# A change to a kernel

A Trainium2 kernel in raw Bass. Each change is traced through the code before it is run; then its result is given, and at the end why.

## The inputs

From the reference program:

~~~python
D_MODEL = 1024
BATCH = 1
SEQ = 512
DEPTH = 1
D_A = 512
HEAD_DIM_A = 128
N_HEADS_A = D_A // HEAD_DIM_A
CHUNK_A = 64
N_HEADS_B = 8
HEAD_DIM_B = 64
D_B = N_HEADS_B * HEAD_DIM_B
IDX_HEADS = 8
IDX_DIM = 64
TOPK_MAX = 256
Q_BLOCK = 128
N_BUCKETS = 32
MAX_DISTANCE = 128
ALPHA = (2 * DEPTH) ** 0.25
BETA = (8 * DEPTH) ** -0.25
LN_EPS = 1e-5
RMS_EPS = 1e-6
SPLITS = [D_A, D_A, D_A, D_A, D_B, D_B, D_B, D_B, IDX_HEADS * IDX_DIM, IDX_DIM, IDX_HEADS, D_MODEL, D_MODEL]
N_IN = sum(SPLITS)
kernel_name = "hgrn2_dsa_gated_hybrid_deepnorm"
_drawn_inputs = setup_inputs
def setup_inputs(seed: int = 0) -> dict:
    key = jax.random.key(seed)
    ks = jax.random.split(key, 12)
    f32 = jnp.float32
    x = jax.random.normal(ks[0], (BATCH, SEQ, D_MODEL), f32)
    w_in = jax.random.normal(ks[1], (DEPTH, D_MODEL, N_IN), f32) * D_MODEL ** -0.5
    b_in = jax.random.normal(ks[2], (DEPTH, N_IN), f32) * 0.02
    w_up_a = jax.random.normal(ks[3], (DEPTH, D_A, D_MODEL), f32) * (D_A ** -0.5) * BETA
    w_up_b = jax.random.normal(ks[4], (DEPTH, D_B, D_MODEL), f32) * (D_B ** -0.5) * BETA
    w_out = jax.random.normal(ks[5], (DEPTH, D_MODEL, D_MODEL), f32) * (D_MODEL ** -0.5) * BETA
    lb_logits = jax.random.normal(ks[6], (DEPTH, D_A), f32) * 0.5
    norm_a_g = 1.0 + 0.02 * jax.random.normal(ks[7], (DEPTH, D_A), f32)
    rel_bias = jax.random.normal(ks[8], (N_BUCKETS, N_HEADS_B), f32) * 0.5
    ln_g = 1.0 + 0.02 * jax.random.normal(ks[9], (DEPTH, D_MODEL), f32)
    ln_b = 0.02 * jax.random.normal(ks[10], (DEPTH, D_MODEL), f32)
    return {"x": x, "w_in": w_in, "b_in": b_in, "w_up_a": w_up_a, "w_up_b": w_up_b, "w_out": w_out,
            "lb_logits": lb_logits, "norm_a_g": norm_a_g, "rel_bias": rel_bias, "ln_g": ln_g, "ln_b": ln_b}
def setup_inputs(seed=0):
    import zlib
    import numpy as np
    out = dict(_drawn_inputs(seed))
    spreads = {}
    factors = {'b_in': 8.0,
     'w_up_b': 2.876,
     'norm_a_g': 8.0,
     'rel_bias': 8.0,
     'ln_g': 2.845,
     'ln_b': 2.92}
    for name, (base, spread) in spreads.items():
        noise = np.random.default_rng([zlib.crc32(name.encode()), seed]).standard_normal(out[name].shape)
        drawn = base * np.exp(spread * noise) if base else spread * noise
        out[name] = __import__('jax').numpy.asarray(drawn.astype(out[name].dtype))
    for name, factor in factors.items():
        out[name] = (out[name] * factor).astype(out[name].dtype)
    return out
~~~

## The kernel

This version passes the check below. Parts that the changes do not touch are left out, as marked.

~~~python
from contextlib import ExitStack
import numpy as np
import concourse.bass as bass
from concourse import mybir
F32 = mybir.dt.float32
F32R = mybir.dt.float32r
I32 = mybir.dt.int32
ALU = mybir.AluOpType
ACT = mybir.ActivationFunctionType
P = 128
D_MODEL, SEQ, DEPTH = 1024, 512, 1
D_A = D_B = 512
HEADS_A, HEADS_B, HEADS_I = 4, 8, 8
# ... lines 14 to 17 left out
KT = D_MODEL // P
TB = SEQ // P
UW = 256
QSCALE = 64 ** -0.5
# ... lines 22 to 31 left out
NMAIN = len(UNITS)
PAIRS = KT // 2
# ... lines 34 to 39 left out
STARTS = [sum(QUARTERS[:u]) for u in range(NMAIN + 1)]
# ... lines 41 to 49 left out
WKI = 64 + HEADS_I
W_ROWS = [n for n in UNITS[1:] if n[0] != "t"] + ["b12"] + ["out_" + n for n in OUT_BLOCKS]
NPROJ = [sum(n != "kiwi" and n not in VI_BLOCKS and not n.startswith("up") for n in UNITS[:u]) for u in range(NMAIN + 1)]
# ... lines 53 to 62 left out
LO_FROM = {24: 79}
SLOTS = {21: 2, **{u: (u + 1) % 2 for u in range(22, NMAIN)}}
Q_DOTS = 4 * 3
Q_ITEM = [(50, 61)[i // 16] + 4 * (i % 16 // 2) // 3 for i in range(len(ITEMS))]
Q_ATTEND = [Q_ITEM[4 * (i // 4) + 3] + 3 for i in range(len(ITEMS))]
Q_GROUP = [Q_ATTEND[4 * n + 3] + 1 for n in range(len(GROUPS))]
Q_PREP = (70, 74)
# ... lines 70 to 76 stand in the diff
OUT_HI_AT = {107: ((0, 0), (0, 1)), 108: ((1, 0),), 109: ((1, 1),), 118: ((2, 0), (2, 1))}
OUT_LO_AT = {107: 0, 108: 1, 118: 2}
OUT_SUMS = {"t1": ("b12", "b11"), "t2": ("b22", "t1"), "t3": ("b12", "b22"), "t4": ("b21", "t2")}
VI_SUMS_AT = {12: "t1", 16: "t3", 20: "t2", 27: "t4"}
Q_SUMS = {75: "t1", 78: "t3", 81: "t2", 92: "t4"}
X_SUMS = 4
X_OF = {"t1": 0, "t2": 1, "t3": 2, "b22": 3}
X_SUM_AT = {8: 0, 9: 1, 10: 2, 11: 3}
X_HI_AT = {13: 0, 25: 1, 26: 2, 27: 3}
X_LO_AT = {15: 0, 26: 1, 28: 2, 30: 3}
# ... lines 87 to 92 stand in the diff
def topk_rounds():
    plan = {}
    for b, first, per in ((1, 20, 1.25), (2, 31, 1.2), (3, 43, 1.15)):
        for r in range(ROUNDS):
            plan.setdefault(first + int(r / per), []).append((b, r))
    return plan
def hybrid_kernel(nc, x_t, x_tok, w_units, w_kiwi, b_cols, b_ia, b_vb, lb_cols, g_cols, rel_bias,
                  ln_g, ln_b, one_hot, ident, causal, tree_masks, out):
    with ExitStack() as ctx:
        def sb(name, shape, dt=F32, stack=ctx):
            return stack.enter_context(nc.sbuf_tensor(name, shape, dt))
        def sem(name):
            return ctx.enter_context(nc.semaphore(name))
        sb("align", [P, (ALIGNED - DMA_SCRATCH - CONST_BYTES) // 4])
        x_hi, x_lo = (sb(n, [P, KT, SEQ], F32R) for n in ("x_hi", "x_lo"))
        w_raw = sb("w_raw", [P, 2, KT * UW])
        w_parts, x_raw, gate_a, s_hi = [], [], [], []
        for n in ("hi", "lo"):
            with ExitStack() as s:
                w_parts.append(sb(f"w_{n}", [P, 3, KT, UW], F32R, s))
            with ExitStack() as s:
                sb(f"two_slots_{n}", [P, 2 * KT * UW], stack=s)
                with ExitStack() as s2:
                    x_raw.append(sb(f"x_raw_{n}", [P, KT // 2, SEQ], stack=s2))
                with ExitStack() as s2:
                    gate_a.append(sb(f"gate_a_{n}", [P, KT // 2, SEQ], stack=s2))
# ... lines 119 to 123 left out
            sb(f"over_{n}", [P, 3 * KT * UW])
# ... lines 125 to 128 left out
        with ExitStack() as s:
# ... lines 130 to 136 left out
            wi_t = score[TB - 1][64:WKI, :]
# ... lines 138 to 143 left out
            with ExitStack() as s2:
                kiwi_raw = sb("kiwi_raw", [P, KT, WKI], stack=s2)
                kiwi_hi, kiwi_lo = (sb(n, [P, KT, WKI], F32R, s2) for n in ("kiwi_hi", "kiwi_lo"))
# ... lines 147 to 176 left out
        with ExitStack() as s:
            with ExitStack() as s2:
                w_late = sb("w_late", [P, 2, PAIRS, SEQ], F32R, s2)
                y_sb = sb("y_sb", [P, TB, D_MODEL], stack=s2)
# ... lines 181 to 202 left out
        with ExitStack() as s:
            ln_gb = sb("ln_gb", [P, 2, D_MODEL], stack=s)
        sb("over_2", [P, 2 * D_MODEL])
# ... lines 206 to 220 left out
        bias = sb("bias", [P, 2 * NMAIN])
# ... lines 222 to 229 left out
        stats, aggr, rstd = sb("stats", [P, TB, 2, 6]), sb("aggr", [P, TB, 2]), sb("rstd", [P, TB, 4])
# ... lines 231 to 242 left out
        t5_row = nc.dram_tensor("t5_row", [HEADS_B, T5W], F32).ap()
        x_in = [sem(f"x_in{k}") for k in range(KT)]
        w_in = [[sem(f"w_in{j}_{a}") for a in range(2)] for j in range(2)]
        first_in = [sem(f"first_in{j}") for j in range(len(FIRST))]
        early_in = sem("early_in")
        kiwi_hi_done, kiwi_lo_done, first_hi_done, first_lo_done = (
# ... lines 249 to 255 stand in the diff
        res_in = [sem(f"res_in{t}") for t in range(TB)]
        y_out = sem("y_out")
        table_full, table_done = sem("table_full"), sem("table_done")
        pool_set, qk_hi_done = sem("pool_set"), sem("qk_hi_done")
        q_twice = [[sem(f"q_twice{g}_{i}") for i in range(2)] for g in range(2)]
        lb_step, lb_exp, lb_log, dve_step = (sem(n) for n in ("lb_step", "lb_exp", "lb_log", "dve_step"))
# ... lines 262 to 293 left out
        y_full, y_aggr = sem("y_full"), sem("y_aggr")
        ln_log, ln_rstd, ln_shift = sem("ln_log"), sem("ln_rstd"), sem("ln_shift")
        ln_scaled, ln_mult = sem("ln_scaled"), sem("ln_mult")
        y_done = [sem("y_done_dve"), sem("y_done_pool")]
        rounds = topk_rounds()
        def unit_width(u):
            return WKI if u < NMAIN and UNITS[u] == "kiwi" else UW
        def raw(u):
            return kiwi_raw if u == 0 else w_raw[:, u % 2, :].rearrange("p (k n) -> p k n", k=KT)
        def slot(u):
            return SLOTS.get(u, u % 2)
# ... lines 305 to 310 stand in the diff
            return x_raw[k // 4][:, k % 4, :]
        def gate_tiles(n, count):
            return gate_a[n // 4][:, n % 4:n % 4 + count, :]
        def split_target(u, kiwi, over_x, ring):
            if u == 0:
                return kiwi
            return ring[:, slot(u), :, :]
# ... lines 318 to 328 left out
        def wait_lo(eng, u, n):
            if u == 0:
                eng.wait_ge(kiwi_lo_done, n)
            elif u == 1:
                eng.wait_ge(first_lo_done, len(FIRST))
            elif u in LO_DVE:
                eng.wait_ge(lo_dve, 4 * LO_DVE.index(u) + n)
            else:
# ... lines 337 to 343 stand in the diff
            eng.wait_ge(proj_out[i], NPROJ[UNITS.index(name)] + 1)
        def wait_block_out(eng, name, i):
            eng.wait_ge(block_out[i], VI_BLOCKS.index(name) + 1)
        def wait_log_out(eng, idx):
            eng.wait_ge(log_out[idx % 2], idx // 2 + 1)
        def wait_turn_out(eng, idx):
# ... lines 350 to 361 left out
        def rows(h):
            return slice(64 * (h % 2), 64 * (h % 2) + 64)
# ... lines 364 to 371 left out
        def queries(b):
            return slice(b * P, b * P + P)
# ... lines 374 to 379 left out
        def flat(ap):
            return ap.rearrange("p a t -> p (a t)")
# ... lines 382 to 422 left out
        def unit_source(u):
            if UNITS[u] in OUT_SUMS:
                return flat(vi_sums[UNITS[u]])
# ... lines 426 to 432 left out
        def vi_stationary(name, j, i):
            c = slice(i * P, i * P + P)
            if name in ("b11", "b21", "t4"):
                k = {"b11": 0, "b21": PAIRS, "t4": PAIRS}[name] + j
                c = slice(HALF + i * P, HALF + i * P + P) if name == "t4" else c
# ... lines 438 to 443 left out
            eng.wait_ge(out_lo, 4 * n + pieces)
        def wait_out_hi(eng, n, half):
            eng.wait_ge(out_hi, 2 * n + half + 1)
        def wait_y_full(eng, name, i):
            eng.wait_ge(y_full, OUT_ORDER.index((OUT_WEIGHTS.index(name), i)) + 1)
        def wait_y_done(eng, t, half):
# ... lines 450 to 455 stand in the diff
        def m_columns(m):
            return slice(0, SEQ if m % 2 else HALF)
        def row_source(t, half):
            return ((c11_bank, c12_bank), (c21_bank, m6_bank))[t // 2][half][t % 2][:]
        def out_stationary(name, j, i):
            c = slice(i * P, i * P + P)
            if name in ("b11", "b21", "t4"):
                odd = {"b11": 0, "b21": 1, "t4": 1}[name]
                c = slice(HALF + i * P, HALF + i * P + P) if name == "t4" else c
# ... lines 465 to 472 left out
        def merged_at(q):
            return next((2 * int(UNITS[u][2]) + i for u, i in leaving(q) if UNITS[u].startswith("up")), None)
        def level_distance(engine, p, lv):
            h = LEVELS[lv]
            c = groups(flat(cum[:, 2 * p:2 * p + 2, :]), h)
# ... lines 478 to 484 left out
        def _(sp):
            def load_half(u, a):
                c = slice(a * KT // 2 * UW, (a + 1) * KT // 2 * UW)
                if UNITS[u] in OUT_SUMS and a == 0:
                    sp.wait_ge(sum_done[UNITS[u]], 16)
                sp.dma_start(w_raw[:, u % 2, c], unit_source(u)[:, c]).then_inc(w_in[u % 2][a], 16)
            def both_halves(g):
                for i in range(2):
                    wait_proj_out(sp, f"qb{g}", i)
                    for h in (4 * g + 2 * i, 4 * g + 2 * i + 1):
                        for tile in (q_hi(h), q_lo(h)):
                            sp.dma_start(tile[rows(h + 1), :].bitcast(F32), tile[rows(h), :].bitcast(F32)).then_inc(q_twice[g][i], 16)
            for k in range(KT):
                sp.dma_start(x_tile(k), x_t[:, k, :]).then_inc(x_in[k], 16)
                for j in first_piece(k):
# ... lines 500 to 506 stand in the diff
                sp.dma_start(vi_sums[name], vi_block(OUT_SUMS[name][0])).then_inc(vi_begun[name], 16)
            def load_out(name):
                if name in OUT_SUMS:
                    sp.wait_ge(sum_done[name], 32)
                sp.dma_start(out_raw(name), out_block(name)).then_inc(out_in[name], 16)
            for u in range(2, NMAIN):
                if UNITS[u] == "qa0":
                    for name, (first, _) in OUT_SUMS.items():
                        sp.dma_start(out_sums[name], out_block(first)).then_inc(sum_begun, 16)
                if UNITS[u] == "up2":
                    sp.wait_ge(o_lo_done, 4)
                    load_out("b11")
                    load_out("b21")
                if u >= 3:
                    wait_lo(sp, u - 2, 4)
                for a in range(2):
                    load_half(u, a)
                if u == 3:
                    for dst, src in ((lb[:, 0, :], lb_cols), (g_a[:], g_cols), (causal_sb[:], causal),
                                     (masks_sb[:], tree_masks), (bias_ia[:], b_ia.partition_broadcast(P)),
                                     (bias_vb[:], b_vb.partition_broadcast(P))):
                        sp.dma_start(dst, src).then_inc(consts_in, 16)
# ... lines 529 to 531 left out
                if u == 5:
                    sp.wait_ge(table_done, 1)
                    sp.dma_start(t5_row, table[:]).then_inc(row_out, 16)
# ... lines 535 to 540 left out
                if u == 8:
                    sp.wait_ge(row_out, 16)
                    slid = bass.AP(t5_row.tensor, t5_row.offset, [[1, P], [T5W, HEADS_B], [1, 2 * P]])
                    sp.dma_start(t5_turned[:], slid).then_inc(t5_in, 16)
            sp.wait_ge(recur_done, HEADS_A)
            sp.dma_start(ln_gb[:, 0, :], ln_g.partition_broadcast(P)).then_inc(ln_in, 16)
            sp.dma_start(ln_gb[:, 1, :], ln_b.partition_broadcast(P)).then_inc(ln_in, 16)
            wait_out_lo(sp, 0, 4)
            load_out("t2")
            wait_lo(sp, UNITS.index("up2"), 4)
            load_out("b22")
            wait_lo(sp, UNITS.index("up3"), 4)
            load_out("t3")
            wait_out_lo(sp, 2, 4)
            load_out("t4")
            sp.wait_ge(part_done, parts(UNITS.index("up3"), 1))
            for t in range(TB):
# ... lines 558 to 567 stand in the diff
                nc.tensor.matmul(dst, a_hi, b_hi, start=first, stop=False)
                nc.tensor.matmul(dst, a_hi, b_lo, start=False, stop=False)
                return nc.tensor.matmul(dst, a_lo, b_hi, start=False, stop=last)
            def wait_piece(u, k):
                if k % 2 == 0:
                    wait_lo(pe, u, k // 2 + 1)
            def wait_bank(u, i):
                if NPROJ[u]:
                    pe.wait_ge(proj_out[i], NPROJ[u])
            def quarter_f(u, i, j):
                if j == 0:
                    wait_bank(u, i)
                c = slice(i * P, i * P + P)
                for k in range(4 * j, 4 * j + 4):
                    if i == 0:
                        wait_piece(u, k)
                    mm = split_product(proj_bank[i][:], w_hi[:, slot(u), k, c], w_lo[:, slot(u), k, c],
                                       x_hi[:, k, :], x_lo[:, k, :], k == 0, k == KT - 1)
                if j == 1:
                    mm.then_inc(part_done, 1)
# ... lines 588 to 594 stand in the diff
                    nc.tensor.matmul(dst, kiwi_lo[:, k, :], x_hi[:, k, :], start=False, stop=False)
                    pe.wait_ge(x_lo_done, k + 1)
                    return nc.tensor.matmul(dst, kiwi_hi[:, k, :], x_lo[:, k, :], start=False, stop=last)
                def first_qi(i, k):
                    c, dst = slice(i * P, i * P + P), proj_bank[i][:]
                    if i == 0:
                        for j in first_piece(k):
# ... lines 602 to 607 left out
                    return nc.tensor.matmul(dst, w_lo[:, 1, k, c], x_hi[:, k, :], start=False, stop=(k == KT - 1))
                for k in range(KT // 2):
# ... lines 610 to 612 left out
                for k in range(KT // 2, KT):
                    done = kiwi(k)
                    if k < KT - 1:
                        first_qi(0, k)
                done.then_inc(part_done, 1)
                first_qi(0, KT - 1).then_inc(part_done, 1)
                for k in range(KT // 2, KT):
                    done = first_qi(1, k)
                done.then_inc(part_done, 1)
            def quarter_block(u, i):
# ... lines 623 to 630 left out
                first = name != "t4"
# ... lines 632 to 636 left out
                for j in range(PAIRS):
# ... lines 638 to 640 left out
                    nc.tensor.matmul(dst, a_hi, b_hi[:, j, :], start=first and j == 0, stop=False,
# ... lines 642 to 646 left out
            def turn_wi():
                pe.wait_ge(wi_done, 1)
                pe.wait_ge(early_in, 32)
                for t in range(TB):
                    mm = nc.tensor.transpose(turn_bank[0][:, t * HEADS_I:(t + 1) * HEADS_I], wi_t[:, queries(t)],
                                             id_sb[64:WKI, 64:WKI])
                pe.wait_ge(table_in, 32)
                nc.tensor.matmul(turn_bank[0][0:HEADS_B, P:P + T5W], rel_sb[:], hot_sb[:], start=True,
                                 stop=True).then_inc(wi_turned, 1)
            def quarter_up(u, i, j):
# ... lines 657 to 667 left out
                c = slice(i * P, i * P + P)
# ... lines 669 to 763 left out
            def diagonal(p):
# ... lines 765 to 768 left out
                for a in range(2):
                    for t in range(TB):
                        c = (a * TB + t) * 32
                        for i in range(0, P, 32):
                            block = slice(t * P + i, t * P + i + 32)
# ... lines 774 to 813 left out
            def side(q):
# ... lines 815 to 825 left out
                for p in range(2):
                    if q == Q_TREE[p] + DIAG_AT:
# ... lines 828 to 830 left out
                for p in range(2):
                    if q == Q_TREE[p] + FAR_AT:
# ... lines 833 to 842 left out
            for u, name in list(enumerate(UNITS))[2:]:
# ... lines 844 to 852 left out
            for n, i in OUT_ORDER:
                name = OUT_WEIGHTS[n]
                bank, (b_hi, b_lo) = out_banks[name][i], out_weights(n)
                first = name in ("b11", "t1", "t2")
# ... lines 857 to 862 left out
                elif name == "t2":
                    pe.wait_ge(mix_done, KT)
                    pe.wait_ge(up_out[1], 2 * KT // 4)
# ... lines 866 to 871 left out
                for j in range(PAIRS):
# ... lines 873 to 879 left out
                    nc.tensor.matmul(bank[:], a_hi, b_hi[:, j, :], start=first and j == 0, stop=False,
# ... lines 881 to 886 left out
        def _(act):
            def round_tiles(u, k, done):
                nc.scalar.activation(split_target(u, kiwi_hi, x_hi, w_hi)[:, k, :], raw(u)[:, k, :],
                                     ACT.Copy).then_inc(done, 1)
            def split_first(j):
                act.wait_ge(first_in[j], 16)
                round_tiles(1, slice(*FIRST[j]), first_hi_done)
            def split_hi(u, a):
# ... lines 895 to 897 left out
                round_tiles(u, slice(4 * a, 4 * a + 4), hi_done)
# ... lines 899 to 901 left out
            def leave_bank(u, i):
# ... lines 903 to 909 left out
                func, b_col = ACT.Identity, bias[:, c:c + 1]
                if kind == "ki":
                    nc.scalar.activation(k_hi2[0:64, :], kiwi_bank[0:64, :], ACT.Identity,
                                         bias=bias[0:64, c:c + 1]).then_inc(k_hi_done, 1)
                    nc.scalar.activation(wi_t, kiwi_bank[64:WKI, :], ACT.Identity,
                                         bias=bias[64:WKI, c:c + 1]).then_inc(wi_done, 1)
                    return
                elif kind == "qi":
                    for h in (2 * tile, 2 * tile + 1):
                        nc.scalar.activation(q_hl[rows(h), h, :], proj_bank[i][rows(h), :], ACT.Identity,
                                             bias=bias[rows(h), c:c + 1]).then_inc(q_hi_done, 1)
                    return
                elif kind in ("qb", "kb"):
                    if name == "kb0" and i == 0:
                        act.wait_ge(t5_done, 2)
                    for h in (2 * tile, 2 * tile + 1):
                        nc.scalar.activation((q_hi if kind == "qb" else k_hl)(h)[rows(h), :], proj_bank[i][rows(h), :],
                                             ACT.Identity, bias=bias[rows(h), c:c + 1]).then_inc(qk_hi_done, 1)
                    return
                elif kind in ("zb", "za"):
                    n = (0 if kind == "zb" else HEADS_B // 2) + 2 * int(name[2]) + i
                    if n == 0:
                        act.wait_ge(x_lo_done, KT)
                        act.wait_ge(s_raw_done, X_SUMS)
                    nc.scalar.activation(gate_tiles(n, 1)[:, 0, :], proj_bank[i][:], ACT.Sigmoid, bias=b_col).then_inc(z_sig, 1)
# ... lines 935 to 955 left out
                nc.scalar.activation(dst, proj_bank[i][:], func, bias=b_col).then_inc(proj_out[i], 1)
            def relu(i):
# ... lines 958 to 962 left out
                nc.scalar.activation(relus[:, i % 2, 0:n], log_bank[i % 2][:, 0:n], ACT.Relu,
                                     scale=QSCALE).then_inc(log_out[i % 2], 1)
            def softmax_exp(i):
# ... lines 966 to 970 left out
                nc.scalar.activation(prob[:, i % 4, 0:n], prob[:, i % 4, 0:n], ACT.Exp,
                                     bias=nmax[:, i % 4:i % 4 + 1], scale=-1.0,
                                     accum_out=prob_sum[:, i % 4:i % 4 + 1]).then_inc(exp_done, 1)
            def normalise(i):
                act.wait_ge(rcp_done, i // 2 + 1)
                n = (ITEMS[i][0] + 1) * P
                nc.scalar.activation(prob[:, i % 4, 0:n], prob[:, i % 4, 0:n], ACT.Copy,
                                     scale=prob_rcp[:, i % 4:i % 4 + 1]).then_inc(norm_done, 1)
            def forget(p, n):
# ... lines 980 to 983 left out
                if n == 0:
                    if p == 0:
                        act.wait_ge(lb_step, 4)
                        nc.scalar.activation(lb[:, 6, :], lb[:, 5, :], ACT.Ln, bias=1.0, scale=-1.0).then_inc(lb_log, 1)
                    nc.scalar.activation(d[:, 0, :], d[:, 0, :], ACT.Exp).then_inc(f_act, 1)
                elif n == 1:
                    nc.scalar.activation(d[:, 0, :], d[:, 0, :], ACT.Ln, bias=1.0).then_inc(f_act, 1)
                elif n == 2:
                    nc.scalar.activation(d[:, 1, :], d[:, 1, :], ACT.Exp, scale=-1.0).then_inc(f_act, 1)
                elif n == 3:
                    act.wait_ge(lb_log, 1)
                    for a in range(2):
                        c = slice(a * SEQ, a * SEQ + SEQ)
                        nc.scalar.activation(d[:, 1, c], d[:, 1, c], ACT.Ln, bias=1.0,
                                             scale=lb[:, 5, 2 * p + a:2 * p + a + 1]).then_inc(f_act, 1)
                else:
                    for a in range(2):
                        nc.scalar.activation(k_a[:, 2 * p + a, :], log_sig[:, 1, a * SEQ:a * SEQ + SEQ], ACT.Exp,
                                             bias=lb[:, 6, 2 * p + a:2 * p + a + 1]).then_inc(k_done, 1)
# ... lines 1003 to 1018 left out
            def level_factors(p, lv):
# ... lines 1020 to 1025 left out
                nc.scalar.activation(v[:, :, 0:h], v[:, :, 0:h], ACT.Exp, scale=-1.0).then_inc(fac_done, 1)
            def tree_copy(p, n):
# ... lines 1028 to 1043 left out
                elif kind == "lv":
                    h = LEVELS[m]
                    for row, col in ((0, 0), (64, 32)):
                        keys = slice(row, row + h)
# ... lines 1048 to 1081 left out
            def inverse_rms(h):
                i = len(ITEMS) + h
                act.wait_ge(turn_full, i + 1)
                nc.scalar.activation(square[:, h % 2, :], turn_bank[i % 2][:], ACT.Ln,
                                     bias=eps[:, 0:1]).then_inc(turn_out[i % 2], 1)
                wait_turn_out(act, i)
                nc.scalar.activation(square[:, h % 2, :], square[:, h % 2, :], ACT.Exp,
                                     scale=-0.5).then_inc(rms_done, 1)
# ... lines 1090 to 1100 left out
            def split_out_hi(n, half):
# ... lines 1102 to 1112 left out
                k = slice(2 * half, 2 * half + 2)
# ... lines 1114 to 1120 left out
            def root(t):
                act.wait_ge(y_aggr, t + 1)
                nc.scalar.activation(rstd[:, t, 0:1], aggr[:, t, 1:2], ACT.Ln, bias=eps[:, 1:2]).then_inc(ln_log, 1)
                act.wait_ge(ln_log, t + 1)
                nc.scalar.activation(rstd[:, t, 1:2], rstd[:, t, 0:1], ACT.Exp, scale=-0.5).then_inc(ln_rstd, 1)
            def shifted(t):
                return sum(bool(halves) for halves in ON_POOL[:t])
            def shift(t):
                nc.scalar.activation(rstd[:, t, 2:3], aggr[:, t, 0:1], ACT.Copy, scale=-1.0).then_inc(ln_shift, 1)
                act.wait_ge(ln_rstd, t + 1)
                act.wait_ge(ln_shift, 2 * shifted(t) + 1)
                nc.scalar.activation(rstd[:, t, 3:4], rstd[:, t, 2:3], ACT.Copy,
                                     scale=rstd[:, t, 1:2]).then_inc(ln_shift, 1)
                act.wait_ge(ln_shift, 2 * shifted(t) + 2)
            def scale_rows(t, half):
                c = slice(half * 512, half * 512 + 512)
                nc.scalar.activation(y_sb[:, t, c], row_source(t, half), ACT.Identity, bias=rstd[:, t, 3:4],
                                     scale=rstd[:, t, 1:2]).then_inc(ln_scaled, 1)
            def side(q):
# ... lines 1140 to 1166 left out
                for p in range(2):
                    if q == Q_TREE[p] + FAR_AT:
# ... lines 1169 to 1172 left out
                for p in range(2):
                    if q == Q_TREE[p] + 8:
                        expand(p)
                for h in range(HEADS_A):
                    if q == Q_TREE[h // 2] + 9:
                        squares(h)
# ... lines 1179 to 1189 stand in the diff
            act.dma_start(hot_sb[:], one_hot).then_inc(table_in, 16)
            act.wait_ge(pool_set, 1)
            nc.scalar.activation(ones_r[:], ones_sb[:], ACT.Copy).then_inc(ones_done, 1)
            for q in range(NQ):
                for u, i in leaving(q):
                    leave_bank(u, i)
# ... lines 1196 to 1219 left out
                if Q_MERGE <= q < Q_MERGE + 4:
                    j = q - Q_MERGE
                    act.wait_ge(branch_a, HEADS_A)
                    if j == 0:
# ... lines 1224 to 1226 left out
                        for n in range(2):
                            nc.scalar.activation(flat(g_b_0[:, 2 * n:2 * n + 2, :]), flat(gate_b_early[n]),
# ... lines 1229 to 1231 left out
                    nc.scalar.activation(flat(o_hi[:, 2 * j:2 * j + 2, :]), flat(z[:, 2 * j % 4:2 * j % 4 + 2, :]),
                                         ACT.Copy).then_inc(o_hi_done, 1)
                if Q_MERGE + 4 <= q < Q_MERGE + 8:
# ... lines 1235 to 1238 left out
                    g = flat(gate_tiles(2 * j, 2))
# ... lines 1240 to 1247 left out
            round_merged(KT - 1)
            keep_first(0)
            keep_first(1)
            round_sums(PAIRS - 1)
            for n in (4, 5, 6):
                for half in range(2):
                    split_out_hi(n, half)
            for i in range(2):
# ... lines 1256 to 1265 stand in the diff
            def link(ins):
                steps[0] += 1
                ins.then_inc(dve_step, 1)
                dve.wait_ge(dve_step, steps[0])
            def split_x(k):
                dve.wait_ge(x_hi_done, k + 1)
# ... lines 1272 to 1288 left out
            def leave_bank(u, i):
                name = UNITS[u]
                kind = name[:2]
                if name == "kiwi" and i == 0:
                    dve.wait_ge(k_hi_done, 1)
                    dve.wait_ge(wi_done, 1)
                    nc.vector.scalar_tensor_tensor(out=k_lo2[0:64, :], in0=kiwi_bank[0:64, :],
                                                   scalar=bias[0:64, 2 * u:2 * u + 1], in1=k_hi2[0:64, :].bitcast(F32),
                                                   op0=ALU.add, op1=ALU.subtract).then_inc(kiwi_out, 1)
# ... lines 1298 to 1300 left out
                elif kind == "qi":
                    c = 2 * u + i
                    for h in (4 * int(name[2]) + 2 * i, 4 * int(name[2]) + 2 * i + 1):
                        dve.wait_ge(q_hi_done, h + 1)
                        ins = nc.vector.scalar_tensor_tensor(
                            out=q_hl[rows(h + 1), h, :], in0=proj_bank[i][rows(h), :], scalar=bias[rows(h), c:c + 1],
                            in1=q_hl[rows(h), h, :].bitcast(F32), op0=ALU.add, op1=ALU.subtract)
                    ins.then_inc(proj_out[i], 1)
                elif kind in ("qb", "kb"):
# ... lines 1310 to 1313 left out
                    for e in range(2):
# ... lines 1315 to 1318 left out
                        ins = nc.vector.scalar_tensor_tensor(out=lo, in0=proj_bank[i][rows(h), :],
                                                             scalar=bias[rows(h), c:c + 1], in1=hi.bitcast(F32),
                                                             op0=ALU.add, op1=ALU.subtract)
# ... lines 1322 to 1325 left out
                elif kind in ("zb", "za"):
                    n = (0 if kind == "zb" else HEADS_B // 2) + 2 * int(name[2]) + i
                    dve.wait_ge(z_sig, n + 1)
                    nc.vector.scalar_tensor_tensor(out=z_part(n), in0=proj_bank[i][:],
                                                   scalar=bias[:, 2 * u + i:2 * u + i + 1], in1=gate_tiles(n, 1)[:, 0, :],
                                                   op0=ALU.add, op1=ALU.mult).then_inc(proj_out[i], 1)
            def leave_block(name, i):
                bank, v_low, a_up = vi_banks[name][i][:], v_b[:, 2 + i, :], v_a[:, i, :]
                if name == "b11":
                    ins = nc.vector.tensor_tensor(v_low, bank, bias_vb[:], ALU.add)
                elif name == "b21":
                    wait_block_out(dve, "b11", i)
                    ins = nc.vector.tensor_tensor(v_b[:, i, :], bank, v_low, ALU.add)
                elif name == "t1":
                    dve.wait_ge(row_out, 16)
                    ins = nc.vector.tensor_tensor(a_up, bank, bias_ia[:], ALU.add)
                elif name == "t2":
                    ins = nc.vector.tensor_tensor(v_low, bank, v_low, ALU.add)
                elif name == "t3":
                    ins = nc.vector.tensor_tensor(v_a[:, 2 + i, :], a_up, bank, ALU.subtract)
                elif name == "t4":
                    ins = nc.vector.tensor_tensor(v_low, bank, v_low, ALU.add)
                else:
                    ins = nc.vector.tensor_tensor(a_up, bank, a_up, ALU.add)
# ... lines 1350 to 1353 left out
            def sum_x(n):
# ... lines 1355 to 1357 left out
                first, second, op = ((a21, a22, ALU.subtract), (xs_raw[:, 0], a11, ALU.subtract),
                                     (a11, a21, ALU.subtract), (a12, xs_raw[:, 1], ALU.add))[n]
                nc.vector.tensor_tensor(xs_raw[:, n], first, second, op).then_inc(s_raw_done, 1)
# ... lines 1361 to 1364 left out
            def scale_w():
                dve.wait_ge(wi_turned, 1)
# ... lines 1367 to 1369 left out
            def add_score(i):
# ... lines 1371 to 1379 left out
                else:
                    dve.wait_ge(relu_used, i)
                    ins = nc.vector.scalar_tensor_tensor(out=score[b][:], in0=relus[:, i % 2, 0:n], scalar=w,
                                                         in1=score[b][:], op0=ALU.mult, op1=ALU.add)
                ins.then_inc(relu_used, 1)
                if h == HEADS_I - 1:
                    dve.wait_ge(relu_used, i + 1)
                    diag = score[b][:, b * P:b * P + P]
                    link(nc.vector.tensor_tensor(diag, diag, causal_sb[:], ALU.add))
# ... lines 1389 to 1401 left out
            def logits(i):
# ... lines 1403 to 1410 left out
                nc.vector.tensor_tensor_reduce(out=prob[:, i % 4, 0:n], in0=log_bank[i % 2][:, 0:n],
                                               in1=logit[:, i % 2, 0:n], scale=-QSCALE, scalar=3e38,
                                               op0=ALU.add, op1=ALU.min,
                                               accum_out=nmax[:, i % 4:i % 4 + 1]).then_inc(log_out[i % 2], 1)
            def invert_sums(i):
# ... lines 1416 to 1418 left out
                pair = slice(i % 4, i % 4 + 2)
# ... lines 1420 to 1430 left out
            def forget(p, n):
                f = flat(cum[:, 2 * p:2 * p + 2, :])
# ... lines 1433 to 1448 left out
                else:
                    dve.wait_ge(f_dve, 4 * p + 4)
                    dve.wait_ge(f_act, 5 * p + 5)
                    link(nc.vector.tensor_tensor(log_sig, log_sig, d[:, 1, :], ALU.add))
                    dve.wait_ge(reset_set, 3)
                    for a in range(2):
                        nc.vector.tensor_tensor_scan(cum[:, 2 * p + a, :], reset[:], log_sig[:, a * SEQ:a * SEQ + SEQ],
                                                     0.0, ALU.mult, ALU.add).then_inc(cum_done, 1)
# ... lines 1457 to 1463 left out
            def far_products_128(p):
# ... lines 1465 to 1469 left out
                for kind, (src, quad0) in enumerate(((k_l, 0), (q_r, 2))):
# ... lines 1471 to 1476 left out
            def far_products_256(p):
                for kind, (src, half) in enumerate(((k_l, 0), (q_r, 256)), 2):
# ... lines 1479 to 1482 left out
            def end_distance(p):
# ... lines 1484 to 1486 left out
                c = flat(cum[:, 2 * p:2 * p + 2, :]).rearrange("p (s t) -> p s t", t=SEG)
                dve.wait_ge(cum_done, 2 * (p + 1))
                nc.vector.tensor_tensor(flat(k_l[:]).rearrange("p (s t) -> p s t", t=SEG),
# ... lines 1490 to 1495 left out
            def level_products(p, lv):
# ... lines 1497 to 1504 left out
                q = groups(flat(q_a[:, 2 * p:2 * p + 2, :]), h)
                k = groups(flat(k_a[:, 2 * p:2 * p + 2, :]), h)
                nc.vector.tensor_tensor(flat(q_c[:, ring]).rearrange("p (n t) -> p n t", t=h), v[:, :, h:2 * h],
# ... lines 1508 to 1551 left out
            def split_first(j):
                dve.wait_ge(first_hi_done, j + 1)
                k = slice(*FIRST[j])
                nc.vector.tensor_tensor(w_lo[:, 1, k, :], raw(1)[:, k, :], w_hi[:, 1, k, :].bitcast(F32),
                                        ALU.subtract).then_inc(first_lo_done, 1)
            def split_lo(u, j):
                wait_hi(dve, u, j)
                k = slice(2 * j, 2 * j + 2)
                done = lo_dve if u else kiwi_lo_done
                nc.vector.tensor_tensor(split_target(u, kiwi_lo, x_lo, w_lo)[:, k, :], raw(u)[:, k, :],
                                        split_target(u, kiwi_hi, x_hi, w_hi)[:, k, :].bitcast(F32),
# ... lines 1563 to 1569 stand in the diff
                    if not UNITS[u].startswith("up"):
                        for piece in {1: (0,), 2: (1, 2, 3)}.get(q - LO_FROM.get(u, hi_quarter(u)), ()):
                            split_lo(u, piece)
            def low_parts_up(q):
                for u in LO_DVE:
                    if UNITS[u].startswith("up"):
                        for piece in {1: (0, 1), 2: (2, 3)}.get(q - hi_quarter(u), ()):
                            split_lo(u, piece)
            def split_branches(j):
# ... lines 1579 to 1581 left out
                nc.vector.tensor_tensor(flat(o_lo[:, 2 * j:2 * j + 2, :]), flat(z[:, 2 * j % 4:2 * j % 4 + 2, :]),
                                        flat(o_hi[:, 2 * j:2 * j + 2, :]).bitcast(F32),
                                        ALU.subtract).then_inc(o_lo_done, 1)
            def merge(m):
# ... lines 1586 to 1599 left out
                nc.vector.tensor_tensor(mx, a_gated, gb, ALU.add).then_inc(mix_done, 1)
# ... lines 1601 to 1605 left out
            def sum_rows(j):
# ... lines 1607 to 1620 left out
                nc.vector.tensor_tensor(s_raw[:, 3, :], odd[:, 0:HALF], s_raw[:, 2, :],
                                        ALU.add).then_inc(s_raw_done, 1)
# ... lines 1623 to 1626 left out
            def row_stats(t, half):
                link(nc.vector.bn_stats(stats[:, t, half, :], row_source(t, half)))
            def aggregate(t):
                nc.vector.bn_aggr(aggr[:, t, :], stats[:, t, :, :].rearrange("p a b -> p (a b)")).then_inc(y_aggr, 1)
            def with_residual(dst, t, half, other):
                c = slice(half * 512, half * 512 + 512)
                return nc.vector.scalar_tensor_tensor(out=dst, in0=y_sb[:, t, c], scalar=ALPHA, in1=other,
                                                      op0=ALU.mult, op1=ALU.add)
# ... lines 1635 to 1639 left out
            def early_rows(i):
                wait_y_full(dve, "t1", i)
                dve.wait_ge(res_in[2 + i], 16)
                link(with_residual(y_sb[:, 2 + i, 512:], 2 + i, 1, c12_bank[i][:]))
                with_residual(c12_bank[i][:], i, 1, c12_bank[i][:]).then_inc(early_12, 1)
            def rows_12(i):
                wait_y_full(dve, "t2", i)
                dve.wait_ge(first_kept, i + 1)
                nc.vector.tensor_tensor(u_sum[:, i, :], m6_bank[i][:], first_sum[:, i, :], ALU.add).then_inc(u_done, 1)
                dve.wait_ge(u_done, i + 1)
                dve.wait_ge(early_12, i + 1)
                nc.vector.tensor_tensor(c12_bank[i][:], c12_bank[i][:], u_sum[:, i, :], ALU.subtract).then_inc(pre_12, 1)
            def rows_22(i):
                t = 2 + i
                wait_y_full(dve, "t3", i)
                link(nc.vector.tensor_tensor(m6_bank[i][:], y_sb[:, t, 512:], c21_bank[i][:], ALU.subtract))
# ... lines 1656 to 1664 stand in the diff
                nc.vector.scalar_tensor_tensor(out=y_sb[:, t, c], in0=y, scalar=rstd[:, t, 1:2], in1=ln_gb[:, 1, c],
                                               op0=ALU.mult, op1=ALU.add).then_inc(y_done[half in ON_POOL[t]], 1)
            def normalise(t):
                for half in range(2):
                    if half not in ON_POOL[t]:
                        normalise_half(t, half)
            def side(q):
# ... lines 1672 to 1715 left out
                for p in range(2):
                    if q == Q_TREE[p] + DIAG_AT:
# ... lines 1718 to 1737 left out
                    split_branches(q - Q_MERGE)
                m = merged_at(q)
                if m is not None:
                    merge(m)
                    if m % 2:
                        sum_rows(m // 2)
# ... lines 1744 to 1751 stand in the diff
                for j in first_piece(k):
                    split_first(j)
            dve.wait_ge(early_in, 32)
            for q in range(NQ):
                side(q)
                if q in X_SUM_AT:
# ... lines 1758 to 1760 left out
                if q == 14:
                    link(nc.vector.tensor_tensor(bias_ia[:], bias_ia[:], bias_vb[:], ALU.add))
# ... lines 1763 to 1768 left out
                if q == 10:
                    dve.wait_ge(wi_turned, 1)
# ... lines 1771 to 1774 left out
            merge(KT - 1)
            sum_rows(PAIRS - 1)
            merge_lo(KT - 1)
# ... lines 1778 to 1800 left out
        def _(pool):
# ... lines 1802 to 1804 left out
            def split_lo(u, j):
# ... lines 1806 to 1809 left out
                k = slice(2 * j, 2 * j + 2)
# ... lines 1811 to 1813 left out
            def bias_and_penalty(i):
# ... lines 1815 to 1827 left out
                nc.gpsimd.tensor_tensor(logit[:, i % 2, n - band:n], t5[:, h, 2 * P - band:],
                                        pen[b][:, n - band:] if b else causal_sb[:], ALU.add).then_inc(logit_pre, 1)
# ... lines 1830 to 1835 left out
            def far_factors(p):
                pool.wait_ge(seg_decay, 5 * (p + 1))
                for n, (dst, x, y) in enumerate(((far_f[:, 2, :, 1:2], far_f[:, 2, :, 2:3], far_g[:, :, 2:3]),
# ... lines 1839 to 1879 left out
            def add_vi_block(name):
# ... lines 1881 to 1884 left out
                nc.gpsimd.dma_start(vi_sums[name], vi_block(second), accum_op=ALU.add,
                                     max_dma_last_dim=8192).then_inc(sum_done[name], 16)
            def add_block(name):
                second = OUT_SUMS[name][1]
                pool.wait_ge(sum_begun, 16 * len(OUT_SUMS))
                if second in OUT_SUMS:
# ... lines 1891 to 1902 stand in the diff
                    add_vi_block(VI_SUMS_AT[q])
                if q in OUT_LO_AT:
                    for piece in range(4):
                        split_out_lo(OUT_LO_AT[q], piece)
                m = merged_at(q)
                if m and m % 2:
                    sum_rows_lo(m // 2)
                if q in Q_SUMS:
                    add_block(Q_SUMS[q])
            for n in range(3, len(OUT_WEIGHTS)):
                for piece in range(4):
                    split_out_lo(n, piece)
            pool.wait_ge(ln_in, 32)
            done = 0
# ... lines 1917 to 1923 stand in the diff
    large = exact + (np.log(np.maximum(d, 1).astype(np.float32) / np.float32(exact))
                     / np.float32(np.log(MAX_DISTANCE / exact)) * (BUCKETS - exact)).astype(np.int32)
    bucket = np.where(d < exact, np.maximum(d, 0), np.minimum(large, BUCKETS - 1))
    hot = np.zeros((BUCKETS, T5W), np.float32)
    hot[bucket, np.arange(T5W)] += 1.0
    hot[BUCKETS - 1] -= 1.0
# ... lines 1930 to 1934 left out
def kernel(**inputs):
# ... lines 1936 to 1939 left out
    def unit(rows_by_tile):
        return rows_by_tile.reshape(KT, P, -1).transpose(1, 0, 2).reshape(P, -1)
# ... lines 1942 to 1946 left out
    w_kiwi = unit(w_in[:, ki:ki + WKI])
    b_cols[0:WKI, 0] = b_in[ki:ki + WKI]
    for name in W_ROWS:
# ... lines 1950 to 1954 left out
        elif kind == "up":
            c = slice(int(name[2]) * UW, int(name[2]) * UW + UW)
# ... lines 1957 to 1961 left out
    arrays = {
        "x_t": x.reshape(SEQ, KT, P).transpose(2, 1, 0), "x_tok": x.reshape(TB, P, D_MODEL),
        "w_units": np.stack(units), "w_kiwi": w_kiwi, "b_cols": b_cols,
# ... lines 1965 to 1975 left out
    out = nc.dram_tensor("out_0", (TB, P, D_MODEL), F32, kind="ExternalOutput").ap()
    hybrid_kernel(nc, *args, out)
    r = run_bass_kernel_spmd(nc, [{f"in_{k}": v for k, v in arrays.items()}], core_ids=[0])
    return r.results[0]["out_0"].reshape(1, SEQ, D_MODEL)
~~~

## The check

Each version is built for the chip and then run in the instruction-level simulator with its race detector on. The run must end, and the outputs must be finite and agree with the reference within bounds. A version can fail by a data race, a semaphore race, a deadlock, NaN or inf, wrong values, a read of memory that it has not written, or a refusal by the build. The simulator fills memory that was never written with NaN and refuses most reads of bytes that still belong to an earlier tile. The race detector takes semaphore waits and drains, with what follows from them, as order. Queue order serves between TensorE's matmuls and transposes, except in the row-tile case below; on another engine it does not order a compute instruction's write after an earlier compute instruction's read, whatever the distance. It also counts as data races, when nothing orders them, two engines on one PSUM bank and 32-partition quadrant, reads included; two matmuls from different row tiles of one tiling mode into one bank and quadrant; and two Pool instructions in which different Q7 cores both read or both write the same 16 partitions, the cores being counted from each operand's start partition. A wait on an engine's compute instruction covers its earlier compute instructions. Most reads of SBUF or PSUM bytes last written under another tensor's name are refused, padding included.

## Change 1, to the kernel above

~~~diff
--- before.py
+++ after.py
@@ -70,7 +70,7 @@
 Q_NEAR = (78, 87)
 Q_TREE = (79, 89)
 TREE_AT = (1, 2, 2, 4, 4, 6, 7)
-DIAG_AT, FAR_AT = 1, 7
+DIAG_AT, FAR_AT = 1, 8
 Q_MERGE = Q_TREE[1] + 11
 Q_LB, Q_LB_END = 24, 58
 LO_DVE = (*range(UNITS.index("ga0"), UNITS.index("up0")), *(UNITS.index(f"up{i}") for i in range(1, 4)))
@@ -87,6 +87,8 @@
 ON_POOL = ((), (0, 1), (1,), ())
 ROUNDS = TOPK // 8
 FIRST = ((0, 1), (1, 2), (2, 4), (4, 6), (6, 8))
+KIWI = ((0, 2), (2, 4), (4, 8))
+LAST_DVE = 384
 WARM = 10
 DMA_SCRATCH, CONST_BYTES, ALIGNED = 4096, 128, 6144
 FAR_COPIES = [sum(b >= 2 and h % 4 < 2 for b, h in ITEMS[:i + 1]) for i in range(len(ITEMS))]
@@ -249,7 +251,7 @@
             sem(n) for n in ("kiwi_hi_done", "kiwi_lo_done", "first_hi_done", "first_lo_done"))
         k_hi_done, q_hi_done, wi_done, kiwi_out, k_twice = (
             sem(n) for n in ("k_hi_done", "q_hi_done", "wi_done", "kiwi_out", "k_twice"))
-        kiwi_in, wi_turned = [sem(f"kiwi_in{a}") for a in range(2)], sem("wi_turned")
+        kiwi_in, wi_turned = [sem(f"kiwi_in{a}") for a in range(len(KIWI))], sem("wi_turned")
         consts_in, table_in, row_out, t5_in = sem("consts_in"), sem("table_in"), sem("row_out"), sem("t5_in")
         t5_done, logit_far = sem("t5_done"), sem("logit_far")
         ln_in = sem("ln_in")
@@ -305,6 +307,11 @@
         def hi_quarter(u):
             late = UNITS[u] in VI_BLOCKS and QUARTERS[u - 1] == 4
             return EARLY_HI.get(u, STARTS[u - 1] + late)
+        def kiwi_piece(k):
+            return next(a for a, (first, end) in enumerate(KIWI) if first <= k < end)
+        def load_kiwi(eng, a):
+            first, end = KIWI[a]
+            eng.dma_start(flat(kiwi_raw[:, first:end, :]), w_kiwi[:, first * WKI:end * WKI]).then_inc(kiwi_in[a], 16)
         def first_piece(k):
             return [j for j in range(len(FIRST)) if FIRST[j][0] == k]
         def x_tile(k):
@@ -337,7 +344,7 @@
                 eng.wait_ge(lo_done, 4 * (u - 2 - sum(d < u for d in LO_DVE)) + n)
         def wait_hi(eng, u, j):
             if u == 0:
-                eng.wait_ge(kiwi_hi_done, j // 2 + 1)
+                eng.wait_ge(kiwi_hi_done, kiwi_piece(2 * j) + 1)
             else:
                 eng.wait_ge(hi_done, 2 * (u - 2) + j // 2 + 1)
         def wait_proj_out(eng, name, i):
@@ -450,6 +457,9 @@
             on_pool = half in ON_POOL[t]
             order = [(v, h) for v in range(TB) for h in range(2) if (h in ON_POOL[v]) == on_pool]
             eng.wait_ge(y_done[on_pool], order.index((t, half)) + 1)
+        def dve_columns(t, half):
+            return slice(half * 512, half * 512 + (LAST_DVE if (t, half) == (TB - 1, 1) else 512))
+        last_columns = slice(512 + LAST_DVE, D_MODEL)
         def m_part(m):
             tiles = (odd_hi, odd_lo) if m % 2 else (even_hi, even_lo)
             return [t[:, m // 2, :] for t in tiles]
@@ -500,7 +510,7 @@
                     c = slice(FIRST[j][0] * UW, FIRST[j][1] * UW)
                     sp.dma_start(w_raw[:, 1, c], w_units[0][:, c]).then_inc(first_in[j], 16)
                 if k == 2:
-                    sp.dma_start(flat(kiwi_raw[:, KT // 2:KT, :]), w_kiwi[:, KT // 2 * WKI:]).then_inc(kiwi_in[1], 16)
+                    load_kiwi(sp, 2)
             sp.dma_start(bias[:], b_cols).then_inc(early_in, 16)
             sp.dma_start(id_sb[:], ident).then_inc(early_in, 16)
             def begin_sum(name):
@@ -558,10 +568,10 @@
                 sp.dma_start(y_sb[:, t, :], x_tok[t]).then_inc(res_in[t], 16)
             for t in range(TB):
                 for half in range(2):
-                    c = slice(half * 512, half * 512 + 512)
+                    c = dve_columns(t, half)
                     wait_y_done(sp, t, half)
                     sp.dma_start(out[t][:, c], y_sb[:, t, c]).then_inc(y_out, 16)
-            sp.wait_ge(y_out, 16 * 2 * TB)
+            sp.wait_ge(y_out, 16 * (2 * TB + 1))
         @block.tensor
         def _(pe):
             def split_product(dst, a_hi, a_lo, b_hi, b_lo, first, last):
@@ -588,7 +598,7 @@
             def opening():
                 def kiwi(k):
                     dst, first, last = kiwi_bank[0:WKI, :], k == 0, k == KT - 1
-                    pe.wait_ge(kiwi_hi_done, k // 4 + 1)
+                    pe.wait_ge(kiwi_hi_done, kiwi_piece(k) + 1)
                     pe.wait_ge(x_hi_done, k + 1)
                     nc.tensor.matmul(dst, kiwi_hi[:, k, :], x_hi[:, k, :], start=first, stop=False)
                     wait_piece(0, k)
@@ -1179,11 +1189,13 @@
                     if q == Q_TREE[h // 2] + 10:
                         inverse_rms(h)
             nc.scalar.preload_act_table_set("sigmoid_and_others")
-            act.dma_start(flat(kiwi_raw[:, 0:KT // 2, :]), w_kiwi[:, 0:KT // 2 * WKI]).then_inc(kiwi_in[0], 16)
+            load_kiwi(act, 0)
             for k in range(KT):
                 round_x(k)
                 for j in first_piece(k):
                     split_first(j)
+                if k == 0:
+                    load_kiwi(act, 1)
             split_hi(2, 0)
             split_hi(2, 1)
             act.dma_start(rel_sb[:], rel_bias).then_inc(table_in, 16)
@@ -1256,10 +1268,14 @@
                 move_u(i)
             for t in range(TB):
                 root(t)
-                if ON_POOL[t]:
+                if ON_POOL[t] or t == TB - 1:
                     shift(t)
                 for half in ON_POOL[t]:
                     scale_rows(t, half)
+            nc.scalar.activation(y_sb[:, TB - 1, last_columns], row_source(TB - 1, 1)[:, LAST_DVE:], ACT.Identity,
+                                 bias=rstd[:, TB - 1, 3:4], scale=rstd[:, TB - 1, 1:2]).then_inc(ln_scaled, 1)
+            act.wait_ge(y_done[1], sum(len(halves) for halves in ON_POOL) + 1)
+            act.dma_start(out[TB - 1][:, last_columns], y_sb[:, TB - 1, last_columns]).then_inc(y_out, 16)
         @block.vector
         def _(dve):
             steps = [0]
@@ -1563,7 +1579,7 @@
                                         ALU.subtract).then_inc(done, 1)
             def round_kiwi(a):
                 dve.wait_ge(kiwi_in[a], 16)
-                k = slice(a * KT // 2, (a + 1) * KT // 2)
+                k = slice(*KIWI[a])
                 nc.vector.tensor_copy(kiwi_hi[:, k, :], kiwi_raw[:, k, :]).then_inc(kiwi_hi_done, 1)
             def low_parts(q):
                 for u in LO_DVE:
@@ -1656,9 +1672,11 @@
                 with_residual(c21_bank[i][:], t, 0, c21_bank[i][:]).then_inc(pre_21, 1)
                 row_stats(t, 1)
             def normalise_half(t, half):
-                c = slice(half * 512, half * 512 + 512)
-                y = row_source(t, half)
+                c = dve_columns(t, half)
+                y = row_source(t, half)[:, 0:c.stop - c.start]
                 dve.wait_ge(y_aggr, t + 1)
+                if (t, half) == (TB - 1, 1):
+                    dve.wait_ge(ln_scaled, sum(len(halves) for halves in ON_POOL) + 1)
                 link(nc.vector.scalar_tensor_tensor(out=y, in0=y, scalar=aggr[:, t, 0:1],
                                                     in1=ln_gb[:, 0, c], op0=ALU.subtract, op1=ALU.mult))
                 dve.wait_ge(ln_rstd, t + 1)
@@ -1744,8 +1762,8 @@
                     merge_lo(m)
                 low_parts_up(q)
             for k in range(KT):
-                if k % 4 == 0:
-                    round_kiwi(k // 4)
+                if k == KIWI[kiwi_piece(k)][0]:
+                    round_kiwi(kiwi_piece(k))
                 if k % 2 == 0:
                     split_lo(0, k // 2)
                 split_x(k)
@@ -1891,12 +1909,11 @@
                     pool.wait_ge(sum_done[second], 32)
                 nc.gpsimd.dma_start(out_sums[name], out_block(second), accum_op=ALU.add,
                                      max_dma_last_dim=8192).then_inc(sum_done[name], 16)
-            def scale_columns(t, half, done):
-                c = slice(half * 512, half * 512 + 512)
+            def scale_columns(t, c, done):
                 pool.wait_ge(ln_scaled, done)
                 nc.gpsimd.tensor_tensor(y_sb[:, t, c], y_sb[:, t, c], ln_gb[:, 0, c], ALU.mult).then_inc(ln_mult, 1)
                 pool.wait_ge(ln_mult, done)
-                nc.gpsimd.tensor_tensor(y_sb[:, t, c], y_sb[:, t, c], ln_gb[:, 1, c], ALU.add).then_inc(y_done[half in ON_POOL[t]], 1)
+                nc.gpsimd.tensor_tensor(y_sb[:, t, c], y_sb[:, t, c], ln_gb[:, 1, c], ALU.add).then_inc(y_done[1], 1)
             for q in range(NQ):
                 side(q)
                 if q in VI_SUMS_AT:
@@ -1917,7 +1934,8 @@
             for t in range(TB):
                 for half in ON_POOL[t]:
                     done += 1
-                    scale_columns(t, half, done)
+                    scale_columns(t, slice(half * 512, half * 512 + 512), done)
+            scale_columns(TB - 1, last_columns, done + 1)
 def t5_one_hot():
     d = np.arange(T5W) - (P - 1)
     exact = BUCKETS // 2
~~~

### Trace

1. Hunks in order.
 - `FAR_AT` goes 7 to 8.
 - `KIWI`, `LAST_DVE` are added.
 - `kiwi_in` becomes three semaphores.
 - `kiwi_piece` and `load_kiwi` are added.
 - `wait_hi` for unit 0 counts pieces.
 - `dve_columns` and `last_columns` (896:1024) are added.
 - SP loads kiwi piece 2; its output slices and final `y_out` count change.
 - PE waits `kiwi_hi_done` per piece.
 - ACT loads pieces 0 and 1, shifts t=3, writes `y_sb[:, 3, 896:1024]` from PSUM, and issues an output DMA.
 - DVE `round_kiwi` follows `KIWI`; `normalise_half` narrows (3,1) and adds a `ln_scaled` wait.
 - Pool `scale_columns` takes a slice and gets a fourth call.

2. Kiwi loads. `load_kiwi` copies `w_kiwi[:, first * WKI:end * WKI]` with WKI = 72: columns 0:144, 144:288, 288:576. The tiles are 0:2, 2:4, 4:8 of `kiwi_raw`, flattened to the same widths. Together they cover all eight tiles once. Each piece has its own semaphore, so `wait_ge(kiwi_in[a], 16)` needs that DMA's full increment. This matches the Trainium skill's DMA page, under which only the full 16 means the data has landed.

3. Could splitting them create a cycle? ACT issues piece 1 after `round_x(0)` and `split_first(0)`. The visible wait there is `first_in[0]`, fed by SP's unconditional opening loads; the body of `round_x` is left out. DVE at k=0 does `round_kiwi(0)`, `split_lo(0, 0)`, `split_x(0)` and `split_first(0)`, and these need ACT's x and first-piece rounding, both issued in ACT's k=0 trip. Piece 1 is needed only at DVE k=2. Piece 2 is issued by SP in its k=2 trip and needed at DVE k=4. No cycle appears in the printed lines.

4. Counts for rounding. `if k == KIWI[kiwi_piece(k)][0]` fires at k = 0, 2, 4, giving `kiwi_hi_done` 1, 2, 3. `split_lo(0, j)` waits `kiwi_piece(2 * j) + 1`: j=0 gives 1, j=1 gives 2, j=2 and j=3 give 3. Each rounding comes earlier on DVE, so no wait is unreachable. The lo subtraction after a hi copy on the same engine still has a real completion wait. PE for k = 0..7 waits 1,1,2,2,3,3,3,3, exactly the piece holding tile k. The lo counter still moves in four pairs, as `k // 2 + 1` asks.

5. Does DVE rounding tile 4 read something not loaded? `slice(*KIWI[2])` is 4:8 and the wait is `kiwi_in[2]`, from SP's piece of exactly 4:8. Piece 1 reads 2:4 after `kiwi_in[1]`. Every byte is written under the name `kiwi_raw`. The added semaphore raises the total by one; the printed declarations do not allow a full count.

6. Tail shift. `shifted(3)` counts the nonempty sets in `ON_POOL[:3]`: 0+1+1 = 2. ACT does t=1: `ln_shift` 1, 2; t=2: 3, 4; t=3: waits 5 then 6. The two new increments are those. `act.wait_ge(ln_rstd, t + 1)` is 4, reached by `root(3)`. So `rstd[:, 3, 1:2]` and `rstd[:, 3, 3:4]` are complete before the new activation reads them as scale and bias.

7. The new PSUM read. `row_source(3, 1)` picks index [1][1][1], which is `m6_bank[1][:]`; columns 384:512 match the 128 columns of `last_columns`. Does DVE still use that bank? `rows_22(1)` writes it and `row_stats(3, 1)` reads it, linked. ACT has passed `wait_ge(y_aggr, 4)` in `root(3)`, after DVE's `aggregate(3)`, and a wait on an instruction covers the earlier ones. Next DVE use is `normalise_half(3, 1)`, which writes columns 0:384 of the same bank. Disjoint columns would not help, since the PSUM page counts bank and quadrant. Its new line waits `ln_scaled` for 3 + 1 = 4.

8. Is 4 the right increment? ACT's `scale_rows` run for (1,0), (1,1), (2,1): `ln_scaled` 1, 2, 3. The new activation makes 4. Only ACT increments it in printed code. DVE's `(3, 0)` half works on `c21_bank[1]`, a different bank, so running alongside ACT is harmless. ACT's fourth increment needs `y_aggr` 4, and nothing printed on ACT waits for `normalise(3)`. The DVE schedule around `aggregate` is left out, though `normalise_half` itself already needs `y_aggr` at 4.

9. The new SBUF write to `y_sb[:, 3, 896:1024]`. Previous contents are the residual DMA and DVE's `with_residual`. DVE reads them in `rows_22(1)` before `aggregate(3)`, so `y_aggr` orders both. Operands are legal: ACT reads PSUM and writes SBUF.

10. Pool. `scale_columns(TB - 1, last_columns, done + 1)` has done = 3, so it waits `ln_scaled` 4, increments `ln_mult` to 4, waits 4, then adds. Both tensors are in SBUF and start at partition 0, so each Q7 core keeps its own partitions. `ln_gb` was covered by `ln_in` 32. For value, ACT gives y·r − m·r, Pool multiplies by g and adds b: the same LayerNorm as DVE's (y − m)·g·r + b.

11. DVE slices. For (3,1), `dve_columns` gives 512:896 and `y` is bank columns 0:384; `ln_gb[:, 0, c]` and the output are also 384 wide. Elsewhere `c.stop - c.start` is 512. Is any column missed? 896:1024 goes through ACT and Pool, so the row is complete.

12. Output. `y_done[1]` takes increments 1..3 for the old Pool halves, then 4. SP waits at most 3 there, ACT waits 3 + 1 = 4. `y_done[0]` order is (0,0), (0,1), (2,0), (3,0), (3,1), five increments; SP waits 5 for the last. The DMAs number eight on SP plus one on ACT, 9·16 = 144 = `16 * (2 * TB + 1)`. Two queues share `y_out`, a danger the DMA page describes for partial counts, yet this single wait asks for the whole total, which no subset can meet.

13. `FAR_AT` 8. Far steps become q = 87 and 97. On ACT the far loop stands before `if q == Q_TREE[p] + 8: expand(p)`, so it still precedes `expand`; tree offset 7 now precedes far. q = 87 also equals `Q_NEAR[1]`. Could a near write for p=1 meet p=0's far operands, or a counter tied to issue order be off? PE and DVE bodies of far, near and tree are largely left out, so this cannot be closed. Q_MERGE is 100, so p=1's far at 97 and `inverse_rms` at 99 still precede it.

14. Weighing. No printed line yields a fault. The riskiest new access is ACT's read of `m6_bank[1]` against DVE's rewrite of that bank, closed by `dve.wait_ge(ln_scaled, sum(len(halves) for halves in ON_POOL) + 1)` and, on the earlier side, by `y_aggr`. The remaining doubt is the far move at q = 87, where a deadlock or race would have to come from unseen lines. The forecast is a pass.

Verdict before the run: it passes the check (chance of passing: 80 in 100).

### Result

The version passed the check.

## Why change 1 passed

A near version failed with a data race:

~~~text
PsumBankConflict: PSUM bank conflict (core 0): Activation READ(bank3) and the earlier DVE WRITE(bank3) both use PSUM bank 3, partitions 0-31, and nothing orders them: the earlier instruction is DVE instruction #552 and engine Activation is only synchronized with DVE instructions through #549.
[cut]
~~~

From that version to this one:

~~~diff
--- before.py
+++ after.py
@@ -1676,4 +1676,6 @@
                 y = row_source(t, half)[:, 0:c.stop - c.start]
                 dve.wait_ge(y_aggr, t + 1)
+                if (t, half) == (TB - 1, 1):
+                    dve.wait_ge(ln_scaled, sum(len(halves) for halves in ON_POOL) + 1)
                 link(nc.vector.scalar_tensor_tensor(out=y, in0=y, scalar=aggr[:, t, 0:1],
                                                     in1=ln_gb[:, 0, c], op0=ALU.subtract, op1=ALU.mult))
~~~

The easiest break is at bank `m6_bank[1]`. `row_source(3, 1)` gives it to both engines: the new ACT `activation` reads columns 384:512, and DVE's `normalise_half(3, 1)` rewrites columns 0:384 in place. `y_aggr` orders ACT's read after the statistics but leaves it free against this later rewrite. Disjoint columns do not separate them. The PSUM page of the Trainium skill and the checker's text both count bank and 32-partition quadrant.

In this version DVE executes `dve.wait_ge(ln_scaled, sum(len(halves) for halves in ON_POOL) + 1)` first. The sum is 3, from (1,0), (1,1) and (2,1), so the wait is for 4. The fourth `ln_scaled` increment belongs to the new activation itself, so the read has completed. No cycle arises in the printed lines: that activation needs `y_aggr`, `ln_log`, `ln_rstd` and `ln_shift`, none of which comes from `normalise_half`.

The near version differs by exactly this guarded wait. Its message reports `Activation READ(bank3)` against `the earlier DVE WRITE(bank3)`, DVE #552, with Activation synchronized only through #549. The message's only tensor name is `bank3`. The pair is likely the new read and the in-place `scalar_tensor_tensor` on `m6_bank[1]`. The same conflict would be a real collision hazard on trn2; no chip run is shown.

The trace in hindsight. Steps 7 and 8 decided it: step 7 rejected disjoint columns as protection and named the bank, and step 8 counted `ln_scaled` to 4 and gave the fourth increment to the new read. Recounts agree: `ln_shift` reaches 6, `y_done[1]` reaches 4, `y_done[0]` has five increments, `y_out` totals 9·16 = 144, and the PE waits are 1,1,2,2,3,3,3,3. Step 13 rested on left-out lines and left `FAR_AT` 8 open at q = 87. The pass settles that doubt for the simulator. It also settles the left-out `round_x` body of step 3 and the left-out DVE order around `aggregate` of step 8 there.

To carry over. When part of a PSUM tile's evacuation moves to another engine while the first still rewrites that bank in place, check for a wait on the new reader's own increment before the rewrite. Disjoint columns and an earlier shared wait do not order the pair.
